# A change to a kernel

A Trainium2 kernel in Tile for eight cores. Each change is traced through the code before it is run; then its result is given, and at the end why.

## The inputs

From the reference program:

~~~python
D_MODEL = 1024
BATCH = 1
SEQ = 1024
DEPTH = 1
D_MIX = D_MODEL
M_HEADS = 4
M_DH = 96
M_W = M_HEADS * M_DH
M_CHUNK = 64
M_CONV = 4
A_HEADS = 6
A_KV = 2
A_DH = 64
A_W = A_HEADS * A_DH
A_KVW = A_KV * A_DH
WINDOW = 128
S_HEADS = 4
S_DH = 64
S_W = S_HEADS * S_DH
S_BLOCK = 128
EPS = 1e-6
SPLITS = (M_W, M_W, M_HEADS, M_HEADS, M_W,
          A_W, A_KVW, A_KVW, A_W,
          S_W, S_W, S_W, S_W)
N_IN = int(sum(SPLITS))
OFFSETS = tuple(int(o) for o in np.cumsum(SPLITS)[:-1])
kernel_name = "hymba_style_mlstm_swa_stickbreak"
_drawn_inputs = setup_float32
def setup_float32(seed: int = 0) -> dict:
    key = jax.random.key(0)
    ks = jax.random.split(key, 20)
    nrm = jax.random.normal
    f32 = jnp.float32
    d = D_MODEL
    return {
        "x": nrm(ks[0], (BATCH, SEQ, d), f32),
        "c": nrm(ks[1], (BATCH, d), f32),
        "w_mod": nrm(ks[2], (DEPTH, d, 3 * d), f32) * (0.5 * d ** -0.5),
        "b_mod": nrm(ks[3], (DEPTH, 3 * d), f32) * 0.02,
        "g_pre": 1.0 + 0.05 * nrm(ks[4], (DEPTH, d), f32),
        "g_post": 1.0 + 0.05 * nrm(ks[5], (DEPTH, d), f32),
        "w_in": nrm(ks[6], (DEPTH, d, N_IN), f32) * d ** -0.5,
        "m_conv_w": nrm(ks[7], (DEPTH, M_CONV, M_W), f32) * M_CONV ** -0.5,
        "m_conv_b": nrm(ks[8], (DEPTH, M_W), f32) * 0.02,
        "m_wq": nrm(ks[9], (DEPTH, M_HEADS, M_DH, M_DH), f32) * M_DH ** -0.5,
        "m_wk": nrm(ks[10], (DEPTH, M_HEADS, M_DH, M_DH), f32) * M_DH ** -0.5,
        "m_b_i": nrm(ks[11], (DEPTH, M_HEADS), f32) * 0.1,
        "m_b_f": 3.0 + 0.5 * nrm(ks[12], (DEPTH, M_HEADS), f32),
        "m_norm_g": 1.0 + 0.05 * nrm(ks[13], (DEPTH, M_W), f32),
        "m_skip": 1.0 + 0.05 * nrm(ks[14], (DEPTH, M_W), f32),
        "a_sinks": nrm(ks[15], (DEPTH, A_HEADS), f32) * 0.5,
        "w_out": nrm(ks[16], (DEPTH, D_MIX, d), f32) * D_MIX ** -0.5,
    }
def setup_float32(seed=0):
    import zlib
    import numpy as np
    out = dict(_drawn_inputs(seed))
    spreads = {}
    factors = {'g_post': 3.543,
     'm_conv_b': 7.75,
     'm_b_i': 200.0,
     'm_norm_g': 5.603,
     'm_skip': 8.0,
     'a_sinks': 140.601}
    for name, (base, spread) in spreads.items():
        noise = np.random.default_rng([zlib.crc32(name.encode()), seed]).standard_normal(out[name].shape)
        drawn = base * np.exp(spread * noise) if base else spread * noise
        out[name] = __import__('jax').numpy.asarray(drawn.astype(out[name].dtype))
    for name, factor in factors.items():
        out[name] = (out[name] * factor).astype(out[name].dtype)
    return out
def setup_inputs():
    return {k: jnp.asarray(v).astype(jnp.bfloat16) for k, v in setup_float32(0).items()}
~~~

## The kernel

This version passes the check below.

~~~python
import numpy as np
import ml_dtypes
import concourse.bass as bass
from concourse import masks
from concourse import mybir
from concourse.libnrt import PhysicalAddress, logical_to_physical_core_id
from concourse.kernels.custom_comms.operand import get_peer_info
BF = mybir.dt.bfloat16
F32 = mybir.dt.float32
ALU = mybir.AluOpType
ACTF = mybir.ActivationFunctionType
AX = mybir.AxisListType
CORES = ("core_a", "core_b", "hbm")
GROUPS = [list(range(8))]
EPS = 1e-6
SLOPES = [2.0 ** (-8.0 * (n + 1) / 6.0) for n in range(6)]
O_MU, O_MV, O_MI, O_MZ = 0, 384, 768, 776
O_AQ, O_AK, O_AV, O_AZ = 1160, 1544, 1672, 1800
O_SQ, O_SK, O_SV, O_SZ = 2184, 2440, 2696, 2952
def input_shard_spec():
    return {
        "w_mod": (None, CORES, None),
        "c": (None, CORES),
    }
def _peer(arm, r):
    logical = arm.logical - arm.logical % 8 + r
    d = PhysicalAddress.from_phys(logical_to_physical_core_id(logical, arm.node_id_4), node_id=arm.node_id_4)
    mask = get_peer_info(arm.pa, d).peer_dma_mask
    return d, mask, bin(mask).count("1")
def _tables():
    p = np.arange(128)
    tok = 2 * (p % 64) + p // 64
    perm = np.zeros((128, 128), np.float32)
    perm[p, tok] = 1.0
    trin = -(tok[:, None] >= tok[None, :]).astype(np.float32)
    smask = np.zeros((2, 128, 4, 128), np.float32)
    mmask = np.zeros((2, 128, 2, 128), np.float32)
    for h in range(2):
        t = 2 * p + h
        for b in range(2):
            s = 128 * b + tok
            smask[h, :, 1 - b] = np.where(s[:, None] < t[None, :], 0.0, -30000.0)
            mmask[h, :, b] = np.where(s[:, None] <= t[None, :], 0.0, -1e30)
        smask[h, :, 2] = smask[h, :, 0]
    f8 = np.ones((8, 144), np.float32)
    f8[:, 0:8] = np.eye(8)
    f8[:, 8:16] = np.triu(np.ones((8, 8)), 1)
    s2 = np.concatenate([tok, tok + 128])
    rel = (128 + tok[:, None] - s2[None, :]).astype(np.float32)
    ok = (rel >= 0) & (rel < 128)
    relt = np.zeros((2, 128, 256), np.float32)
    relt[0] = np.where(ok & (s2[None, :] >= 128), rel, 1e30)
    relt[1] = np.where(ok, rel, 1e30)
    flg = np.zeros((2, 128, 1), np.float32)
    flg[1] = 1.0
    return dict(
        trin=trin.astype(ml_dtypes.bfloat16), perm=perm, f8=f8,
        smask=smask.reshape(2, 128, 512).astype(ml_dtypes.bfloat16),
        mmask=mmask.reshape(2, 128, 256).astype(ml_dtypes.bfloat16),
        relt=relt.astype(ml_dtypes.bfloat16), flg=flg,
    )
def kernel(tc, ins, outs):
    nc = tc.nc
    V, A, P, T, SP = nc.vector, nc.scalar, nc.gpsimd, nc.tensor, nc.sync
    out = outs[0]
    tabs = {k: nc.inline_tensor(v, name="tab_" + k) for k, v in _tables().items()}
    pid = nc.partition_id()
    h = nc.snap(pid % 2, min_val=0, max_val=1)
    prv = nc.snap((pid + 7) % 8, min_val=0, max_val=7)
    nz = nc.snap((pid + 7) // 8, min_val=0, max_val=1)
    with tc.sbuf_pool(name="sb", bufs=1) as sb, tc.psum_pool(name="ps", bufs=1) as pp:
        def tile(shape, dt, name, bufs=1, tag=None):
            return sb.tile(shape, dt, name=name, tag=tag or name, bufs=bufs)
        cnt = [0]
        def pst(shape, dt=F32, tag="mm", bufs=None):
            cnt[0] += 1
            return pp.tile(shape, dt, name=f"{tag}{cnt[0]}", tag=tag, bufs=bufs or {"mm": 2, "x": 5, "acc": 1}[tag])
        def after(b, a):
            b, a = getattr(b, "ins", b), getattr(a, "ins", a)
            tc.add_manual_dep(b, a.name, mybir.DependencyInfo(mybir.DependencyClass.NoSync, mybir.DependencyReason.DATA), reason="order")
            return b
        ms = tc.manual_schedule()
        ms.__enter__()
        zer = tile([128, 128], BF, "zer")
        zer5 = tile([128, 512], BF, "zer5")
        V.memset(zer5[:], 0.0)
        V.memset(zer[:], 0.0)
        xb2 = tile([128, 2, 1024], BF, "xb2")
        rowsA = tile([32, 128], BF, "rowsA")
        ident_ = tile([128, 128], BF, "ident_")
        ident = ident_[:]
        negones_ = tile([128, 128], BF, "negones_")
        negones = negones_[:]
        V.memset(negones, -1.0)
        rowsG = tile([8, 128], BF, "rowsG")
        r8 = lambda ap: ap.rearrange("o (j p) -> (o j) p", p=128)
        ccol = tile([128, 1], BF, "ccol")
        wm = tile([128, 3072], BF, "wm")
        wmv = ins["w_mod"][0]
        trin_ = tile([128, 128], BF, "trin_")
        trin = trin_[:]
        A.dma_start(out=ccol[:], in_=ins["c"].rearrange("o p -> p o"))
        A.dma_start(out=wm[:, 0:1024], in_=wmv[:, 0:1024])
        A.dma_start(out=wm[:, 1024:2048], in_=wmv[:, 1024:2048])
        A.preload_act_table_set("silu_and_others")
        P.dma_start(out=rowsA[8:32], in_=r8(ins["b_mod"]))
        P.dma_start(out=rowsA[0:8], in_=r8(ins["g_pre"]))
        masks.make_identity(nc, ident)
        rowsB = tile([28, 96], BF, "rowsB")
        P.dma_start(out=rowsB[0:16], in_=ins["m_conv_w"][0].rearrange("k (g c) -> (k g) c", c=96))
        P.dma_start(out=rowsB[16:20], in_=ins["m_conv_b"].rearrange("o (g c) -> (o g) c", c=96))
        P.dma_start(out=rowsB[20:24], in_=ins["m_norm_g"].rearrange("o (g c) -> (o g) c", c=96))
        P.dma_start(out=rowsB[24:28], in_=ins["m_skip"].rearrange("o (g c) -> (o g) c", c=96))
        P.dma_start(out=rowsG[:], in_=r8(ins["g_post"]))
        wi = ins["w_in"][0].rearrange("(k p) c -> p k c", p=128)
        bulk = []
        def bulk_dma(o, i, depth=680000):
            size = 2 if o.dtype == BF else 4
            for n_ in o.shape:
                size *= n_
            d = SP.dma_start(out=o, in_=i)
            ahead = 0
            for d0, s0 in reversed(bulk):
                if ahead >= depth:
                    tc.add_manual_dep(d.ins, d0.ins.name, mybir.DependencyInfo(mybir.DependencyClass.Sync, mybir.DependencyReason.DATA), reason="bulk depth")
                    break
                ahead += s0
            bulk.append((d, size))
        def xload(b, who):
            xv = ins["x"][0, bass.ds(who * 128, 128)].rearrange("(t h) d -> h t d", h=2)
            for hh in range(2):
                bulk_dma(xb2[64 * hh:64 * hh + 64, b], xv[hh])
        xload(1, pid)
        xload(0, prv)
        def wload(name, c0, n, parts=2):
            w = tile([128, 8, n], BF, name)
            st = 8 // parts
            for a in range(parts):
                bulk_dma(w[:, st * a:st * a + st], wi[:, st * a:st * a + st, c0:c0 + n])
            return w
        bif = tile([128, 2, 4], BF, "bif")
        wG = wload("wG", O_MI, 8, 1)
        wS = wload("wS", O_SQ, 512, 8)
        flg = tile([128, 1], F32, "flg")
        bulk_dma(flg[:], tabs["flg"][bass.ds(nz, 1)].rearrange("o p c -> (o p) c"))
        f8 = tile([8, 144], F32, "f8")
        bulk_dma(f8[:], tabs["f8"][:, :])
        ident8, stril8, ones8 = f8[:, 0:8], f8[:, 8:16], f8[:, 16:144]
        erow = f8[:, 16:144]
        perm = tile([128, 128], F32, "perm")
        bulk_dma(perm[:], tabs["perm"][:, :])
        wMu = wload("wMu", O_MU, 384, 4)
        wqk = tile([96, 2, 4, 96], BF, "wqk")
        bulk_dma(wqk[:, 0], ins["m_wq"][0].rearrange("g d e -> d g e"))
        bulk_dma(wqk[:, 1], ins["m_wk"][0].rearrange("g d e -> d g e"))
        wMv = wload("wMn", O_MV, 384, 4)
        relt = tile([128, 256], BF, "relt")
        bulk_dma(relt[:], tabs["relt"][bass.ds(nz, 1)].rearrange("o p c -> (o p) c"))
        snk = tile([128, 6], BF, "snk")
        bulk_dma(snk[:], ins["a_sinks"][0:1, :].partition_broadcast(128).rearrange("p o f -> p (o f)"))
        mmask = tile([128, 2, 128], BF, "mmask")
        bulk_dma(mmask[:], tabs["mmask"][bass.ds(h, 1)].rearrange("o p (b t) -> (o p) b t", b=2))
        wA = wload("wA", O_AQ, 640, 4)
        wSv = wload("wSv", O_SV, 256, 2)
        bulk_dma(wm[:, 2048:3072], wmv[:, 2048:3072])
        wZm = wload("wZm", O_MZ, 384, 4)
        wZs = wload("wZs", O_SZ, 256, 2)
        wZa = wload("wZa", O_AZ, 384, 4)
        smask = tile([128, 4, 128], BF, "smask")
        bulk_dma(smask[:], tabs["smask"][bass.ds(h, 1)].rearrange("o p (b t) -> (o p) b t", b=4))
        bulk_dma(trin, tabs["trin"][:, :])
        wo = ins["w_out"][0]
        wo_as = tile([128, 5, 1024], BF, "wo_as")
        wo_m = tile([96, 4, 1024], BF, "wo_m")
        wov = wo[384:1024].rearrange("(b p) d -> p b d", p=128)
        wov2 = wo[0:384].rearrange("(g p) d -> p g d", p=96)
        for b in range(5):
            bulk_dma(wo_as[:, b:b + 1], wov[:, b:b + 1], 200000)
        for gg in range(4):
            bulk_dma(wo_m[:, gg:gg + 1], wov2[:, gg:gg + 1], 200000)
        mhalf = tile([128, 4], F32, "mhalf")
        V.memset(mhalf[:], -0.5)
        gmod = tile([128, 8], F32, "gmod")
        epsc = tile([128, 1], F32, "epsc")
        V.memset(epsc[:], EPS)
        onesr = tile([128, 128], F32, "onesr")
        V.memset(onesr[:], 1.0)
        onesb = tile([128, 128], BF, "onesb")
        V.memset(onesb[:], 1.0)
        vMs = tile([128, 8, 97], BF, "vMs")
        V.memset(vMs[:, :, 96:97], 1.0)
        moda = tile([128, 8, 16], F32, "moda")
        gMs, gMr = [tile([128, 8, 2], F32, n) for n in ("gMs", "gMr")]
        qkMs, qkMr = [tile([96, 8, 192], BF, n) for n in ("qkMs", "qkMr")]
        vMr = tile([128, 8, 97], BF, "vMr")
        qkSs, qkSr = [tile([64, 8, 192], BF, n) for n in ("qkSs", "qkSr")]
        vSs, vSr = [tile([128, 8, 40], F32, n) for n in ("vSs", "vSr")]
        ymS, ymr = [tile([96, 8, 64], BF, n) for n in ("ymS", "ymr")]
        ysS, ysr = [tile([128, 8, 64], BF, n) for n in ("ysS", "ysr")]
        shared = [moda, gMr, qkMr, vMr, qkSr, vSr, ymr, ysr]
        cc_ctx = tc.collective(replica_groups=GROUPS, shared_outs=[s_[:] for s_ in shared], sems=8)
        cc = cc_ctx.__enter__()
        def coll(k, out_ap, in_ap, **pat):
            inc = cc.remote_dma_broadcast_einops(out_ap, in_ap, remote_sem=cc.sems[k], **pat)
            trig = cc.last_trigger
            cc.wait_inc(cc.sems[k], inc, acquire=[out_ap])
            return trig
        A2A = dict(rearrange="R p S f -> S p R f")
        S = {}
        def keep_warm(n):
            if S.get("live") is not None:
                live = S["live"]
                for _ in range(n):
                    T.matmul(live, zer[:], zer5[:, 0:live.shape[1]], start=False, stop=False, skip_group_check=True)
                return
            warm = pst([128, 512], tag="acc")
            for _ in range(n):
                T.matmul(warm[:], zer[:], zer5[:], start=True, stop=True, skip_group_check=True)
        keep_warm(6)
        A.activation(ccol[:], ccol[:], ACTF.Silu)
        A.preload_act_table_set("natural_log_exp_and_others")
        tps = pst([128, 32], BF)
        T.transpose(tps[:], rowsA[:], ident[0:32, 0:32])
        colA = tile([128, 32], F32, "colA")
        V.tensor_copy(colA[:], tps[:])
        V.tensor_scalar(colA[:, 8:32], colA[:, 8:32], 0.125, None, ALU.mult)
        V.tensor_scalar(colA[:, 16:24], colA[:, 16:24], 0.125, None, ALU.add)
        mps = pst([128, 16])
        for j in range(16):
            T.matmul(mps[:, j:j + 1], wm[:, 128 * j:128 * (j + 1)], ccol[:], start=True, stop=True)
        junk = tile([128, 1024], BF, "junk")
        ssx = tile([128, 3], F32, "ssx")
        rx = tile([128, 2], F32, "rx")
        xn = tile([128, 2, 1024], BF, "xn")
        KD = 5
        xo = [pst([128, KD, 128], BF, tag="x"), pst([128, 8 - KD, 128], BF, tag="x")]
        tl = {1: [xo[k // KD][:, k % KD] for k in range(8)]}
        modm = tile([128, 16], F32, "modm")
        hT = tile([128, 8, 2, 128], BF, "hT")
        gs = tile([128, 8], F32, "gs")
        modf = tile([128, 16], F32, "modf")
        def norm1(b):
            if b == 0:
                A.activation(junk[:], xb2[:, b], ACTF.Square, accum_out=ssx[:, b:b + 1])
            else:
                A.activation(junk[:, 0:640], xb2[:, b, 0:640], ACTF.Square, accum_out=ssx[:, b:b + 1])
                V.scalar_tensor_tensor(junk[:, 640:1024], xb2[:, b, 640:1024], 1.0, xb2[:, b, 640:1024], ALU.mult, ALU.mult, accum_out=ssx[:, 2:3])
                V.tensor_tensor(ssx[:, b:b + 1], ssx[:, b:b + 1], ssx[:, 2:3], ALU.add)
            A.activation(rx[:, b:b + 1], ssx[:, b:b + 1], ACTF.Ln, bias=epsc[:], scale=1.0 / 1024)
            A.activation(rx[:, b:b + 1], rx[:, b:b + 1], ACTF.Exp, scale=-0.5)
        def norm2(b):
            V.tensor_scalar(xn[:, b], xb2[:, b], rx[:, b:b + 1], None, ALU.mult)
        def norm3(b, tiles):
            for k in range(8):
                T.transpose(tiles[k], xn[:, b, 128 * k:128 * (k + 1)], ident)
        def modulate(b, tiles, ks, act):
            for k in ks:
                if act:
                    A.activation(hT[:, k, b], tiles[k], ACTF.Identity, bias=modf[:, k:k + 1], scale=gs[:, k:k + 1])
                else:
                    V.tensor_scalar(hT[:, k, b], tiles[k], gs[:, k:k + 1], modf[:, k:k + 1], ALU.mult, ALU.add)
        V.tensor_tensor(modm[:], mps[:], colA[:, 8:24], ALU.add)
        norm1(1)
        tpb = pst([96, 28], BF)
        T.transpose(tpb[:], rowsB[:], ident[0:28, 0:28])
        tpg = pst([128, 8], BF)
        T.transpose(tpg[:], rowsG[:], ident[0:8, 0:8])
        keep_warm(2)
        cdiag = tile([96, 4, 4, 96], BF, "cdiag")
        def cdiags(gg):
            P.tensor_tensor(cdiag[:, gg], ident[0:96, 0:96].unsqueeze(1).to_broadcast([96, 4, 96]), cw[:, gg].unsqueeze(2).to_broadcast([96, 4, 96]), ALU.mult)
        coll(0, moda[:], modm[:], repeat="R p f -> S p R f")
        P.dma_start(out=bif[:, 0], in_=ins["m_b_i"][0:1, :].partition_broadcast(128).rearrange("p o f -> p (o f)"))
        P.dma_start(out=bif[:, 1], in_=ins["m_b_f"][0:1, :].partition_broadcast(128).rearrange("p o f -> p (o f)"))
        V.tensor_scalar(xn[:, 1], xb2[:, 1], rx[:, 1:2], None, ALU.mult)
        colB = tile([96, 28], F32, "colB")
        V.tensor_copy(colB[:], tpb[:])
        V.tensor_scalar(colB[:, 20:24], colB[:, 20:24], 0.5, None, ALU.mult)
        V.tensor_scalar(colB[:, 24:28], colB[:, 24:28], 0.25, None, ALU.mult)
        cw = colB[:, 0:16].rearrange("p (k g) -> p g k", k=4)
        colG = tile([128, 8], BF, "colG")
        V.tensor_copy(colG[:], tpg[:])
        norm3(1, tl[1])
        norm1(0)
        cdiags(0)
        keep_warm(5)
        V.tensor_reduce(modf[:], moda[:].rearrange("p r f -> p f r"), AX.X, ALU.add)
        V.tensor_tensor(gs[:], modf[:, 8:16], colA[:, 0:8], ALU.mult)
        modulate(1, tl[1], range(0, KD), False)
        modulate(1, tl[1], range(KD, 8), True)
        def proj(ps, lhs, rhs):
            for k in range(8):
                T.matmul(ps, lhs(k), rhs(k), start=(k == 0), stop=(k == 7))
        own = lambda k: hT[:, k, 1]
        both = lambda k: hT[:, k].rearrange("p b t -> p (b t)")
        gh = lambda ap: ap.rearrange("p (g h) f -> p g h f", h=2)
        hU = tile([128, 8, 2, 66], BF, "hU")
        def prev_t():
            xp = [pst([128, KD, 128], BF, tag="x"), pst([128, 8 - KD, 128], BF, tag="x")]
            tl[0] = [xp[k // KD][:, k % KD] for k in range(8)]
            norm3(0, tl[0])
        def g_proj():
            psg = pst([128, 8])
            proj(psg[:], own, lambda k: wG[:, k])
            gsrc = psg[:].rearrange("p (q g) -> p g q", q=2).unsqueeze(2).to_broadcast([128, 4, 2, 2])
            bsrc = bif[:].rearrange("p q g -> p g q").unsqueeze(2).to_broadcast([128, 4, 2, 2])
            V.tensor_tensor(gh(gMs[:]), gsrc, bsrc, ALU.add)
            coll(1, gMr[:], gMs[:], **A2A)
        def mv_proj():
            S["n"] = psn = pst([128, 384])
            proj(psn[:], own, lambda k: wMv[:, k])
        def mv_evict():
            A.copy(gh(vMs[:])[:, :, 0, 0:96], S["n"][:].rearrange("p (g w) -> p g w", g=4))
        def hu_own():
            V.tensor_copy(hU[:, :, :, 2:66], hT[:, :, 1].rearrange("p k (q t) -> p k q t", q=2))
        def prev_d():
            modulate(0, tl[0], range(0, KD), False)
        def prev_a():
            modulate(0, tl[0], range(KD, 8), True)
        def hu_halo():
            V.tensor_scalar(hU[:, :, :, 0:2], hT[:, :, 0].rearrange("p k (q t) -> p k q t", q=2)[:, :, :, 62:64], flg[:], None, ALU.mult)
        qkv = qkSs[:].rearrange("p (b e h) f -> p b e h f", e=2, h=2)
        def sq_proj():
            S["sq"] = psq_ = pst([128, 2, 128], tag="x")
            for b in range(2):
                proj(psq_[:, b], lambda k: wS[:, k, 128 * b:128 * b + 128], own)
        def sk_proj():
            S["sk"] = psk_ = pst([128, 2, 128], tag="x")
            for b in range(2):
                proj(psk_[:, b], lambda k: wS[:, k, 256 + 128 * b:256 + 128 * b + 128], own)
        def sq_evict():
            for e in range(2):
                rows = slice(64 * e, 64 * e + 64)
                A.copy(qkv[:, :, e, :, 128:192], S["sq"][rows].rearrange("p b (h t) -> p b h t", h=2))
        def sk_evict():
            for e in range(2):
                rows = slice(64 * e, 64 * e + 64)
                V.tensor_scalar(qkv[:, :, e, 0, 0:128], S["sk"][rows], 0.125, None, ALU.mult)
            V.tensor_copy(gh(qkSs[:])[:, :, 1, 0:128], gh(qkSs[:])[:, :, 0, 0:128])
            coll(4, qkSr[:], qkSs[:], **A2A)
        def sv_proj():
            S["sv"] = psv = pst([128, 256])
            proj(psv[:], own, lambda k: wSv[:, k])
        def sv_evict():
            A.copy(gh(vSs[:, :, 0:32].bitcast(BF)), S["sv"][:].rearrange("p (g w) -> p g w", g=4).unsqueeze(2).to_broadcast([128, 4, 2, 64]))
            coll(5, vSr[:], vSs[:], **A2A)
        def g_gate():
            gps = pst([128, 8])
            for j in range(8):
                T.matmul(gps[:, j:j + 1], wm[:, 2048 + 128 * j:2048 + 128 * (j + 1)], ccol[:], start=True, stop=True)
            V.tensor_tensor(vSs[:, :, 32:40], gps[:].unsqueeze(1).to_broadcast([128, 8, 8]), colA[:, 24:32].unsqueeze(1).to_broadcast([128, 8, 8]), ALU.add)
        NP = 4
        PW = 1024 // NP
        zts = [tile([128, 7, PW], BF, f"zt{q}", tag=("wS", "zt1", "zt2", "zt3")[q]) for q in range(NP)]
        yf = tile([8, 128], F32, "yf")
        yc = tile([8, 128], F32, "yc")
        li = tile([8, 128], F32, "li")
        nlf = tile([8, 128], F32, "nlf")
        nB = tile([8, 128], F32, "nB")
        av_ = tile([8, 128], F32, "av_")
        Mg = tile([8, 128], F32, "Mg")
        nBh = tile([8, 64], F32, "nBh")
        Mh = tile([8, 64], F32, "Mh")
        blk = tile([8, 8, 64], F32, "blk")
        msc = tile([1, 9], F32, "msc")
        mm_ = tile([8, 64], F32, "mm_")
        Mrow = tile([128, 4, 128], F32, "Mrow")
        acol = tile([128, 12], F32, "acol")
        emn = tile([128, 4], F32, "emn")
        argd = tile([128, 2, 4, 128], F32, "argd", tag="xn")
        half_t = lambda ap: ap.rearrange("r (t q) -> r q t", q=2)[:, bass.ds(h, 1), :].rearrange("r o t -> r (o t)")
        def gate0():
            S["g"] = gps = pst([8, 2, 128])
            for q in range(2):
                T.matmul(gps[:, q], gMr[:, :, q], perm[:], start=True, stop=True)
        def gate1():
            gps = S["g"]
            A.activation(yc[:], gps[:, 1], ACTF.Exp, scale=-1.0)
            A.activation(yc[:], yc[:], ACTF.Ln, bias=1.0)
            V.tensor_scalar(yf[:], gps[:, 1], -1.0, None, ALU.mult)
            V.tensor_copy(li[:], gps[:, 0])
            V.memset(msc[:, 0:1], 0.0)
        def gate2():
            V.scalar_tensor_tensor(nlf[:], yf[:], 40.0, yc[:], ALU.max, ALU.min)
            V.tensor_tensor_scan(nB[:], ones8, nlf[:], 0.0, ALU.mult, ALU.add)
            ops_ = pst([8, 1])
            T.matmul(ops_[:], stril8, nB[:, 127:128], start=True, stop=True)
            V.scalar_tensor_tensor(av_[:], nB[:], ops_[:], li[:], ALU.add, ALU.add)
            V.tensor_tensor_scan(Mg[:], ones8, av_[:], -1e30, ALU.mult, ALU.max)
            V.tensor_scalar(nBh[:], half_t(nB[:]), ops_[:], None, ALU.add)
        def gate3():
            mps1 = pst([1, 8])
            T.matmul(mps1[:], Mg[:, 127:128], ident8, start=True, stop=True)
            V.tensor_tensor_scan(msc[:, 1:9], ones8[0:1, 0:8], mps1[:], 0.0, ALU.mult, ALU.max)
        def gate4():
            mps2 = pst([8, 1])
            T.matmul(mps2[:], msc[:, 0:8], onesr[0:1, 0:1], start=True, stop=True)
            V.tensor_scalar(Mh[:], half_t(Mg[:]), mps2[:], None, ALU.max)
            V.tensor_tensor(mm_[:], Mh[:], nBh[:], ALU.subtract)
        def gate5():
            V.tensor_tensor(blk[:], Mh[:].unsqueeze(1).to_broadcast([8, 8, 64]), ident8.unsqueeze(2).to_broadcast([8, 8, 64]), ALU.mult)
            mrp = pst([128, 8, 64])
            T.matmul(mrp[:].rearrange("p r t -> p (r t)"), erow[:, 0:128], blk[:].rearrange("p r t -> p (r t)"), start=True, stop=True)
            aps = pst([128, 16])
            for q in range(2):
                T.matmul(aps[64 * q:64 * q + 64, 0:8], av_[:].rearrange("r (t q) -> r q t", q=2)[:, q], ident8, start=True, stop=True)
                T.matmul(aps[64 * q:64 * q + 64, 8:12], mm_[:], ident8.rearrange("k (i q) -> k q i", q=2)[:, q], start=True, stop=True)
            A.copy(Mrow[:].rearrange("p i t -> p (i t)"), mrp[:].rearrange("p r t -> p (r t)"))
            V.tensor_copy(acol[:], aps[:, 0:12])
            V.tensor_scalar(emn[:], acol[:, 8:12], -1.0, 40.0, ALU.mult, ALU.min)
        def gate6():
            for b in range(2):
                V.scalar_tensor_tensor(argd[:, b], Mrow[:], -1.0, mmask[:, b].unsqueeze(1).to_broadcast([128, 4, 128]), ALU.mult, ALU.add)
        uT = tile([96, 4, 3, 66], BF, "uT")
        cu = tile([96, 4, 128], BF, "cu")
        cue = tile([96, 4, 128], F32, "cue")
        U = {}
        def u_head(gg):
            if gg % 2 == 0:
                U[gg // 2] = pst([96, 2, 2, 66], tag="x")
            proj(U[gg // 2][:, gg % 2], lambda k: wMu[:, k, 96 * gg:96 * gg + 96], lambda k: hU[:, k])
        def u_evict(b):
            A.copy(uT[:, 2 * b:2 * b + 2, 0:2], U[b][:])
        def u_shift():
            V.tensor_copy(uT[:, :, 2, 0:65], uT[:, :, 0, 1:66])
        def conv(b):
            if b == 0:
                U["c"] = psc = pst([96, 4, 128])
                T.matmul(psc[:], rowsB[:], ident[0:28, 16:20].unsqueeze(2).to_broadcast([28, 4, 128]), start=True, stop=False, skip_group_check=True)
            psc = U["c"]
            for gg in (2 * b, 2 * b + 1):
                for kk in range(4):
                    o = 2 + (kk - 3) // 2
                    c = (kk + 1) % 2
                    T.matmul(psc[:, gg], cdiag[:, gg, kk], uT[:, gg, c:c + 2, o:o + 64], start=False, stop=(kk == 3), skip_group_check=True)
        def conv_act():
            A.activation(cue[:], U["c"][:], ACTF.Tanh, scale=0.5)
        def conv_fin():
            V.scalar_tensor_tensor(cu[:], cue[:], 1.0, U["c"][:], ALU.add, ALU.mult)
        def qk_mm():
            U["q"] = pst([96, 4, 128])
            U["k"] = pst([96, 4, 128])
            for gg in range(4):
                T.matmul(U["q"][:, gg], wqk[:, 0, gg], cu[:, gg], start=True, stop=True)
            for gg in range(4):
                T.matmul(U["k"][:, gg], wqk[:, 1, gg], cu[:, gg], start=True, stop=True)
        def qk_evict():
            A.activation(gh(qkMs[:])[:, :, :, 128:192], U["q"][:].rearrange("p g (h t) -> p g h t", h=2), ACTF.Identity, scale=float(0.5 * 96 ** -0.5))
        def qk_evict2():
            V.tensor_scalar(gh(qkMs[:])[:, :, 0, 0:128], U["k"][:], 0.5, None, ALU.mult)
            V.tensor_copy(gh(qkMs[:])[:, :, 1, 0:128], gh(qkMs[:])[:, :, 0, 0:128])
            coll(3, qkMr[:], qkMs[:], **A2A)
        LAY = (
            ((7, 0, 384, 128), (6, 128, 384, 128), (5, 256, 256, 256)),
            ((4, 0, 256, 256), (2, 256, 128, 256)),
            ((2, 0, 384, 128), (3, 128, 128, 384)),
            ((1, 0, 0, 512),),
            ((0, 0, 0, 512),),
        )
        OFF = {7: (0, 128), 6: (128, 128), 5: (256, 256), 4: (512, 256), 2: (768, 384), 3: (1152, 384), 1: (1536, 512), 0: (2048, 512)}
        WHERE = {}
        for b_, ent in enumerate(LAY):
            for j_, o_, c_, n_ in ent:
                WHERE.setdefault(j_, []).append((b_, o_, c_, n_))
        spb = tile([128, 2560], BF, "spb")
        atb = tile([128, 2560], BF, "atb")
        spt = {j: spb[:, o:o + n] for j, (o, n) in OFF.items()}
        att = {j: atb[:, o:o + n] for j, (o, n) in OFF.items()}
        X = {}
        accs = tile([128, 2, 512], BF, "accs")
        p76 = tile([128, 128], BF, "p76")
        vS2 = tile([128, 8, 2, 64], BF, "vS2")
        def st_z(b):
            X[b] = x_ = pst([128, 512], tag="x")
            if b == 0:
                T.matmul(x_[:], ident, smask[:].rearrange("p b t -> p (b t)"), start=True, stop=False, skip_group_check=True)
            elif b <= 2:
                T.matmul(x_[:], zer[:], zer5[:], start=True, stop=False, skip_group_check=True)
            for j, o, c, n in LAY[b]:
                T.matmul(x_[:, o:o + n], qkSr[:, j, 0:128], qkSr[:, c // 64:(c + n) // 64, 128:192], start=(b > 2), stop=False, skip_group_check=True)
                if b > 0 and c == 128 * (j // 2):
                    T.matmul(x_[:, o:o + 128], ident, smask[:, 1 - j % 2], start=False, stop=False, skip_group_check=True)
        def st_sp(b):
            A.activation(spb[:, 512 * b:512 * b + 512], X[b][:], ACTF.Softplus)
        def suffix_mm(j, lhs, rhs, c0):
            for b, o, c, n in WHERE[j]:
                lo = max(c, c0)
                if lo < c + n:
                    T.matmul(X[b][:, o + lo - c:o + n], lhs, rhs[:, lo - c0:c + n - c0], start=False, stop=False, skip_group_check=True)
        def st_t(b):
            if b == 0:
                for j in (7, 6, 5):
                    suffix_mm(j, trin, spt[j], 128 * (j // 2))
                suffix_mm(6, negones, spt[7], 384)
                suffix_mm(5, negones, p76[:], 384)
            elif b == 1:
                suffix_mm(4, trin, spt[4], 256)
                suffix_mm(4, negones, spt[5], 256)
                suffix_mm(4, negones, p76[:], 384)
            elif b == 2:
                for j in (3, 2):
                    suffix_mm(j, trin, spt[j], 128)
                    suffix_mm(j, negones, accs[:, 0, 256:512], 256)
                suffix_mm(2, negones, spt[3], 128)
            elif b == 3:
                suffix_mm(1, trin, spt[1], 0)
                suffix_mm(1, negones, accs[:, 1, 128:512], 128)
            else:
                suffix_mm(0, trin, spt[0], 0)
                suffix_mm(0, negones, accs[:, 1, 128:512], 128)
                suffix_mm(0, negones, spt[1], 0)
        def st_acc(gi):
            if gi == 0:
                V.tensor_tensor(p76[:], spt[7], spt[6], ALU.add)
            elif gi == 1:
                V.tensor_tensor(accs[:, 0, 256:512], spt[5], spt[4], ALU.add)
                V.tensor_tensor(accs[:, 0, 384:512], accs[:, 0, 384:512], p76[:], ALU.add)
            else:
                V.tensor_tensor(accs[:, 1, 128:512], spt[3], spt[2], ALU.add)
                V.tensor_tensor(accs[:, 1, 256:512], accs[:, 1, 256:512], accs[:, 0, 256:512], ALU.add)
        def st_a(b):
            A.activation(atb[:, 512 * b:512 * b + 512], X[b][:], ACTF.Exp)
        def st_v(gi):
            if gi == 0:
                S["av"] = pst([128, 512], tag="acc")
                S["live"] = S["av"][:]
                T.matmul(S["av"][:], zer[:], zer5[:], start=True, stop=False, skip_group_check=True)
            for j in ((7, 6, 5, 4), (3, 2), (1, 0))[gi]:
                T.matmul(S["av"][:, 128 * (j // 2):512], vS2[:, j].rearrange("p d c -> p (d c)"), att[j], start=False, stop=(j == 0), skip_group_check=True)
            if gi == 2:
                S["live"] = None
        def tab_sp():
            A.preload_act_table_set("softplus")
        def tab_exp():
            A.preload_act_table_set("exp_and_others")
        def vm_send():
            V.tensor_copy(gh(vMs[:])[:, :, 1, 0:96], gh(vMs[:])[:, :, 0, 0:96])
            coll(2, vMr[:], vMs[:], **A2A)
        def zt_clear(q):
            P.memset(zts[q][:], 0.0)
        def st_vdup():
            P.tensor_copy(vS2[:], vSr[:, :, 0:32].bitcast(BF).unsqueeze(2).to_broadcast([128, 8, 2, 64]))
        def st_out():
            A.activation(ysS[:].rearrange("p r t -> p (r t)"), S["av"][:], ACTF.Copy, scale=0.5)
            coll(7, ysr[:], ysS[:], **A2A)
        Pm = {}
        ssm = tile([128, 4], F32, "ssm")
        dab = tile([128, 4], F32, "dab")
        jk2 = tile([128, 4, 96], F32, "jk2")
        hn = tile([128, 4, 96], BF, "hn")
        ec = tile([128, 6], F32, "ec")
        def ml_d(j):
            S["D", j] = D = tile([128, 128], BF, f"D{j}")
            A.activation(D[:], argd[:, j % 2, j // 2], ACTF.Exp, bias=acol[:, j:j + 1])
        def ml_f(i):
            if i == 0:
                V.tensor_tensor(ec[:].rearrange("p (i b) -> p i b", b=2), acol[:, 0:6].rearrange("p (i b) -> p i b", b=2), Mrow[:, 1:4, 0:1].to_broadcast([128, 3, 2]), ALU.subtract)
                A.activation(ec[:], ec[:], ACTF.Exp)
            n = 384 - 128 * i
            S["F", i] = F = tile([128, n], F32, f"F{i}")
            A.activation(F[:], Mrow[:].rearrange("p i t -> p (i t)")[:, 512 - n:512], ACTF.Exp, bias=Mrow[:, i + 1, 0:1], scale=-1.0)
        def ml_p(j):
            i = j // 2
            c0 = 128 * i
            n = 512 - c0
            ps = pst([128, 512], tag="x")
            T.matmul(ps[:, 0:n], qkMr[:, j, 0:128], qkMr[:, c0 // 64:8, 128:192], start=True, stop=True)
            Pm[j] = tile([128, 512], BF, f"Pm{j}")
            V.tensor_tensor(Pm[j][:, c0:c0 + 128], ps[:, 0:128], S["D", j][:], ALU.mult)
            if n > 128:
                V.scalar_tensor_tensor(Pm[j][:, c0 + 128:512], ps[:, 128:n], ec[:, j:j + 1], S["F", i][:], ALU.mult, ALU.mult)
        def ml_num(i):
            if i == 0:
                S["num"] = pst([128, 4, 97], tag="acc")
                S["live"] = S["num"][:].rearrange("p i c -> p (i c)")
                T.matmul(S["live"], zer[:], zer5[:, 0:388], start=True, stop=False, skip_group_check=True)
            num = S["num"]
            for j in range(2 * i + 2):
                T.matmul(num[:, i], Pm[j][:, 128 * i:128 * i + 128], vMr[:, j], start=False, stop=(j == 2 * i + 1), skip_group_check=True)
            if i == 3:
                S["live"] = None
        def ml_norm():
            num = S["num"]
            A.activation(jk2[:], num[:, :, 0:96], ACTF.Square)
            V.tensor_reduce(ssm[:], jk2[:], AX.X, ALU.add)
        def ml_norm2():
            num = S["num"]
            V.tensor_copy(dab[:], num[:, :, 96])
            V.scalar_tensor_tensor(dab[:], dab[:], -1.0, dab[:], ALU.mult, ALU.max)
            V.tensor_tensor(dab[:], dab[:], emn[:], ALU.max)
            V.tensor_tensor(dab[:], dab[:], dab[:], ALU.mult)
            V.tensor_scalar(dab[:], dab[:], EPS, None, ALU.mult)
        def ml_norm3():
            V.scalar_tensor_tensor(ssm[:], ssm[:], 1.0 / 96, dab[:], ALU.mult, ALU.add)
            P.tensor_tensor(ssm[:], ssm[:], mhalf[:, 0:4], ALU.pow)
        def ml_out():
            V.tensor_tensor(hn[:], S["num"][:, :, 0:96], ssm[:].unsqueeze(2).to_broadcast([128, 4, 96]), ALU.mult)
        def ml_out2():
            hps = pst([96, 4, 128], BF)
            for i in range(4):
                T.transpose(hps[:, i], hn[:, i], ident)
            V.tensor_copy(ymS[:].rearrange("p r t -> p (r t)"), hps[:].rearrange("p i t -> p (i t)"))
            coll(6, ymr[:], ymS[:], **A2A)
        qA = tile([128, 3, 128], BF, "qA")
        kA = tile([128, 2, 256], BF, "kA")
        avN = tile([128, 2, 128], BF, "avN")
        snf = tile([128, 6], F32, "snf")
        Sf = tile([128, 6, 256], F32, "Sf", tag="wMu")
        mx = tile([128, 6], F32, "mx")
        sbias = tile([128, 6, 256], F32, "sbias")
        ngm = tile([128, 6], F32, "ngm")
        es = tile([128, 6], F32, "es")
        Pa = tile([128, 6, 256], BF, "Pa")
        sums = tile([128, 6], F32, "sums")
        PT = tile([128, 6, 2, 128], BF, "PT", tag="wSv")
        ya = tile([128, 3, 128], BF, "ya")
        def sw_q():
            S["swq"] = psq = pst([128, 3, 128])
            for b in range(3):
                proj(psq[:, b], lambda k: wA[:, k, 128 * b:128 * b + 128], own)
        def sw_qe():
            A.activation(qA[:], S["swq"][:], ACTF.Identity, scale=0.125)
        def sw_k():
            S["swk"] = psk = pst([128, 256])
            proj(psk[:], lambda k: wA[:, k, 384:512], both)
        def sw_ke():
            for kv in range(2):
                V.tensor_copy(kA[64 * kv:64 * kv + 64, kv], S["swk"][64 * kv:64 * kv + 64])
            for kv in range(2):
                V.tensor_copy(kA[64 - 64 * kv:128 - 64 * kv, kv], kA[64 * kv:64 * kv + 64, kv])
        def sw_v():
            S["swv"] = psav = pst([128, 2, 128])
            for b in range(2):
                proj(psav[:, b], lambda k: hT[:, k, b], lambda k: wA[:, k, 512:640])
        def sw_ve():
            A.activation(avN[:], S["swv"][:], ACTF.Copy, scale=0.5)
        def sw_s(n):
            b, e = n // 2, n % 2
            ps = pst([128, 256])
            rows = slice(64 * e, 64 * e + 64)
            T.matmul(ps[:], qA[rows, b], kA[rows, n // 3], start=True, stop=True)
            V.tensor_tensor_reduce(Sf[:, n], ps[:], sbias[:, n], 1.0, snf[:, n:n + 1], ALU.add, ALU.max, mx[:, n:n + 1])
        def sw_b(n):
            P.tensor_scalar(sbias[:, n], relt[:], float(-SLOPES[n]), None, ALU.mult)
        def sw_max0():
            V.tensor_copy(snf[:], snk[:])
        def sw_max2():
            V.tensor_scalar(ngm[:], mx[:], -1.0, None, ALU.mult)
            V.tensor_tensor(es[:], snf[:], mx[:], ALU.subtract)
        def sw_e(a):
            for n in range(3 * a, 3 * a + 3):
                A.activation(Pa[:, n], Sf[:, n], ACTF.Exp, bias=ngm[:, n:n + 1], accum_out=sums[:, n:n + 1])
            if a:
                A.activation(es[:], es[:], ACTF.Exp)
        def sw_n():
            V.tensor_tensor(sums[:], sums[:], es[:], ALU.add)
            V.reciprocal(sums[:], sums[:])
        def sw_t(b):
            S["tp", b] = tp = pst([128, 2, 2, 128], BF)
            for e in range(2):
                for kb in range(2):
                    T.transpose(tp[:, e, kb], Pa[:, 2 * b + e, 128 * kb:128 * kb + 128], ident)
        def sw_te(b):
            V.tensor_copy(PT[:, 2 * b:2 * b + 2], S["tp", b][:])
        yan = tile([128, 6, 64], BF, "yan")
        def sw_v2():
            psa = pst([128, 6, 64])
            for n in range(6):
                kv = n // 3
                for kb in range(2):
                    T.matmul(psa[:, n], PT[:, n, kb], avN[:, kb, 64 * kv:64 * kv + 64], start=(kb == 0), stop=(kb == 1))
            S["psa"] = psa
        def sw_y():
            V.tensor_tensor(yan[:], S["psa"][:], sums[:].unsqueeze(2).to_broadcast([128, 6, 64]), ALU.mult)
        def sw_o():
            S["ya"] = psb = pst([128, 3, 128], BF, tag="acc")
            for b in range(3):
                T.transpose(psb[:, b], yan[:, 2 * b:2 * b + 2].rearrange("p n d -> p (n d)"), ident)
        zM = tile([96, 4, 128], BF, "zM")
        zA = tile([128, 3, 128], BF, "zA")
        zS = tile([128, 2, 128], BF, "zS")
        skc = tile([96, 4, 128], BF, "skc")
        ngz = tile([96, 4, 128], BF, "ngz")
        skz = tile([96, 4, 128], BF, "skz")
        ym = tile([96, 4, 128], BF, "ym")
        ys = tile([128, 2, 128], BF, "ys")
        def z_proj(name, shape, w, n, m):
            S[name] = ps = pst(shape, tag="x")
            for b in range(n):
                proj(ps[:, b], lambda k: w[:, k, m * b:m * b + m], own)
        def z_act(name, shape):
            S[name, "e"] = e = tile(shape, F32, name + "e")
            A.activation(e[:], S[name][:], ACTF.Tanh, scale=0.5)
        def z_fin(name, z):
            V.scalar_tensor_tensor(z[:], S[name, "e"][:], 1.0, S[name][:], ALU.add, ALU.mult)
        def sk_pre():
            P.tensor_tensor(skc[:], cu[:], colB[:, 24:28].unsqueeze(2).to_broadcast([96, 4, 128]), ALU.mult)
        def ya_fin():
            V.tensor_tensor(ya[:], S["ya"][:], zA[:], ALU.mult)
        def emn_exp():
            A.activation(emn[:], emn[:], ACTF.Exp)
        def ym_pre():
            V.tensor_tensor(skz[:], skc[:], zM[:], ALU.mult)
            V.tensor_tensor(ngz[:], zM[:], colB[:, 20:24].unsqueeze(2).to_broadcast([96, 4, 128]), ALU.mult)
        def ym_fin():
            V.tensor_tensor(ym[:], ymr[:].rearrange("p (g h) t -> p g (h t)", h=2), ngz[:], ALU.mult)
            V.tensor_tensor(ym[:], ym[:], skz[:], ALU.add)
        def ys_fin():
            for e in range(2):
                rows = slice(64 * e, 64 * e + 64)
                yv = ysr[rows].rearrange("p (b e h) t -> p b e h t", e=2, h=2)[:, :, e]
                V.tensor_tensor(ys[rows].rearrange("p b (h t) -> p b h t", h=2), yv, zS[rows].rearrange("p b (h t) -> p b h t", h=2), ALU.mult)
        ggc = tile([128, 8], F32, "ggc")
        ggr = tile([128, 1024], F32, "ggr")
        ggd = tc.dram_tile([1024], F32, name="ggd")
        def gg_pre():
            V.tensor_reduce(gmod[:], vSr[:, :, 32:40].rearrange("p r f -> p f r"), AX.X, ALU.add)
            P.tensor_tensor(ggc[:], gmod[:], colG[:], ALU.mult)
        def gg_dma():
            SP.dma_start(out=ggd[:].rearrange("(j p) -> p j", p=128), in_=ggc[:])
            SP.dma_start(out=ggr[:], in_=ggd[:].unsqueeze(0).partition_broadcast(128).rearrange("p o f -> p (o f)"))
        fin = tile([128, 1024], BF, "fin")
        so = tile([128, 3], F32, "so")
        ro = tile([128, 1], F32, "ro")
        yg = tile([128, 1024], F32, "yg", tag="wm")
        first = [True, True]
        def o_alloc():
            S["po"] = [pst([128, 512], tag="x") for _ in range(2)]
        def out_mm(items, halves, last):
            po = S["po"]
            for half in halves:
                for n_, (l, r) in enumerate(items):
                    T.matmul(po[half][:], l, r[:, 512 * half:512 * half + 512], start=first[half], stop=(last and n_ == len(items) - 1), skip_group_check=True)
                    first[half] = False
        def o_m(halves=(0, 1), last=False):
            out_mm([(ym[:, gg], wo_m[:, gg]) for gg in range(4)], halves, last)
        def o_s(halves=(0, 1), last=False):
            out_mm([(ys[:, b], wo_as[:, 3 + b]) for b in range(2)], halves, last)
        def o_a(halves=(0, 1), last=False):
            out_mm([(ya[:, b], wo_as[:, b]) for b in range(3)], halves, last)
        def zM_proj():
            z_proj("zM", [96, 4, 128], wZm, 4, 96)
        def zS_proj():
            z_proj("zS", [128, 2, 128], wZs, 2, 128)
        def zA_proj():
            z_proj("zA", [128, 3, 128], wZa, 3, 128)
        def zM_act():
            z_act("zM", [96, 4, 128])
        def zS_act():
            z_act("zS", [128, 2, 128])
        def zA_act():
            z_act("zA", [128, 3, 128])
        def zM_fin():
            z_fin("zM", zM)
        def zS_fin():
            z_fin("zS", zS)
        def zA_fin():
            z_fin("zA", zA)
        norm2(0)
        g_proj()
        hu_own()
        cdiags(1)
        sq_proj()
        prev_t()
        prev_d()
        prev_a()
        hu_halo()
        sk_proj()
        sq_evict()
        sk_evict()
        gate0()
        gate1()
        tab_exp()
        u_head(0)
        u_head(1)
        cdiags(2)
        u_evict(0)
        gate2()
        u_head(2)
        cdiags(3)
        gate3()
        u_head(3)
        u_evict(1)
        u_shift()
        gate4()
        sw_b(0)
        sw_b(1)
        sw_b(2)
        sw_b(3)
        sw_b(4)
        sw_b(5)
        conv(0)
        conv(1)
        conv_act()
        gate5()
        mv_proj()
        mv_evict()
        conv_fin()
        qk_mm()
        qk_evict()
        qk_evict2()
        vm_send()
        sw_max0()
        gate6()
        sw_k()
        sw_ke()
        sw_q()
        sw_qe()
        ml_f(0)
        ml_d(0)
        ml_d(1)
        sw_s(0)
        sw_s(1)
        ml_f(1)
        ml_d(2)
        ml_d(3)
        sw_s(2)
        g_gate()
        sv_proj()
        sv_evict()
        sw_s(3)
        zM_proj()
        zM_act()
        sw_s(4)
        sw_s(5)
        sw_max2()
        ml_p(0)
        ml_p(1)
        zM_fin()
        ml_f(2)
        ml_d(4)
        ml_d(5)
        ml_d(6)
        ml_d(7)
        zS_proj()
        zS_act()
        ml_p(2)
        ml_p(3)
        sw_e(0)
        sw_e(1)
        zS_fin()
        ml_num(0)
        ml_num(1)
        zA_proj()
        zA_act()
        ml_p(4)
        ml_p(5)
        ml_p(6)
        ml_p(7)
        ml_num(2)
        ml_num(3)
        emn_exp()
        tab_sp()
        st_vdup()
        ml_norm2()
        ml_norm()
        ml_norm3()
        zA_fin()
        sw_n()
        st_z(0)
        st_sp(0)
        st_z(1)
        st_sp(1)
        st_z(2)
        st_sp(2)
        ml_out()
        ml_out2()
        st_z(3)
        st_sp(3)
        st_z(4)
        st_sp(4)
        tab_exp()
        sk_pre()
        ym_pre()
        st_acc(0)
        sw_v()
        sw_ve()
        sw_t(0)
        sw_te(0)
        st_t(0)
        st_t(1)
        st_a(0)
        st_acc(1)
        sw_t(1)
        sw_te(1)
        st_t(2)
        st_a(1)
        st_a(2)
        st_acc(2)
        sw_t(2)
        sw_te(2)
        st_t(3)
        st_a(3)
        st_t(4)
        st_a(4)
        sw_v2()
        sw_y()
        gg_pre()
        gg_dma()
        st_v(0)
        st_v(1)
        st_v(2)
        st_out()
        sw_o()
        zt_clear(0)
        zt_clear(1)
        zt_clear(2)
        zt_clear(3)
        ya_fin()
        ym_fin()
        o_alloc()
        keep_warm(4)
        o_m()
        o_a((0, 1))
        ys_fin()
        o_s((0,), True)
        po = S["po"]
        o_s((1,), True)
        A.activation(junk[:, 0:512], po[0][:], ACTF.Square, scale=1.0 / 32, accum_out=so[:, 0:1])
        V.tensor_scalar(so[:, 2:3], so[:, 0:1], EPS, None, ALU.add)
        V.tensor_tensor(yg[:, 0:512], po[0][:], ggr[:, 0:512], ALU.mult)
        A.activation(junk[:, 512:1024], po[1][:], ACTF.Square, scale=1.0 / 32, accum_out=so[:, 1:2])
        V.tensor_tensor(ro[:], so[:, 2:3], so[:, 1:2], ALU.add)
        P.tensor_tensor(ro[:], ro[:], mhalf[:, 0:1], ALU.pow)
        V.tensor_tensor(yg[:, 512:1024], po[1][:], ggr[:, 512:1024], ALU.mult)
        for q in range(NP):
            cs = slice(PW * q, PW * q + PW)
            V.scalar_tensor_tensor(fin[:, cs], yg[:, cs], ro[:], xb2[:, 1, cs], ALU.mult, ALU.add)
        cc_ctx.__exit__(None, None, None)
        ms.__exit__(None, None, None)
        with tc.collective(replica_groups=GROUPS, shared_outs=[z_[:] for z_ in zts], sems=NP) as cf:
            for arm in tc.SwitchCoreId([mybir.EngineType.Pool], n=128):
                r = arm.logical % 8
                if r != 0:
                    d, mask, _ = _peer(arm, 0)
                    for q in range(NP):
                        cf.remote_dma(zts[q][:, r - 1], fin[:, PW * q:PW * q + PW], remote_sem=cf.sems[q], pid=d.pnc, routing_id=d.rid, dma_engine_mask=mask)
                else:
                    cf.wait_entry_barrier(synchronizes=[])
                    total = sum(_peer(arm, q)[2] for q in range(1, 8))
                    for q in range(NP):
                        cf.wait_inc(cf.sems[q], total, acquire=[zts[q][:]])
        ov = out[0].rearrange("(r t h) d -> h t r d", r=8, h=2)
        for q in range(NP):
            cs = slice(PW * q, PW * q + PW)
            if q % 2 == 0:
                cs2 = slice(PW * q, PW * q + 2 * PW)
                SP.dma_start(out=ov[0][:, 0, cs2], in_=fin[0:64, cs2])
                A.dma_start(out=ov[1][:, 0, cs2], in_=fin[64:128, cs2])
            SP.dma_start(out=ov[0][:, 1:8, cs], in_=zts[q][0:64])
            A.dma_start(out=ov[1][:, 1:8, cs], in_=zts[q][64:128])
~~~

## The check

Each version is built for the chip and then run in the instruction-level simulator with its race detector on. The run must end, and the outputs must be finite and agree with the reference within bounds. A version can fail by a data race, a semaphore race, a deadlock, NaN or inf, wrong values, a read of memory that it has not written, or a refusal by the build. The simulator fills memory that was never written with NaN and refuses most reads of bytes that still belong to an earlier tile. Tile gives a tile its slot at its first write; tiles of one tag take their slots in the order in which the code first writes them, while other ready work may be reordered; a deadlock over slots is found when the kernel is built.

## Change 1, to the kernel above

~~~diff
--- before.py
+++ after.py
@@ -627,7 +627,7 @@
             for kv in range(2):
                 V.tensor_copy(kA[64 * kv:64 * kv + 64, kv], S["swk"][64 * kv:64 * kv + 64])
             for kv in range(2):
-                V.tensor_copy(kA[64 - 64 * kv:128 - 64 * kv, kv], kA[64 * kv:64 * kv + 64, kv])
+                P.tensor_copy(kA[64 - 64 * kv:128 - 64 * kv, kv], kA[64 * kv:64 * kv + 64, kv])
         def sw_v():
             S["swv"] = psav = pst([128, 2, 128])
             for b in range(2):
@@ -700,8 +700,8 @@
         def emn_exp():
             A.activation(emn[:], emn[:], ACTF.Exp)
         def ym_pre():
-            V.tensor_tensor(skz[:], skc[:], zM[:], ALU.mult)
-            V.tensor_tensor(ngz[:], zM[:], colB[:, 20:24].unsqueeze(2).to_broadcast([96, 4, 128]), ALU.mult)
+            P.tensor_tensor(skz[:], skc[:], zM[:], ALU.mult)
+            P.tensor_tensor(ngz[:], zM[:], colB[:, 20:24].unsqueeze(2).to_broadcast([96, 4, 128]), ALU.mult)
         def ym_fin():
             V.tensor_tensor(ym[:], ymr[:].rearrange("p (g h) t -> p g (h t)", h=2), ngz[:], ALU.mult)
             V.tensor_tensor(ym[:], ym[:], skz[:], ALU.add)
@@ -792,11 +792,11 @@
         conv(0)
         conv(1)
         conv_act()
-        gate5()
         mv_proj()
         mv_evict()
         conv_fin()
         qk_mm()
+        gate5()
         qk_evict()
         qk_evict2()
         vm_send()
~~~

### Trace

1. The hunks.
   - Hunk 1: in `sw_ke`, the second loop's `kA` half-to-half copy moves from `V` to `P`. It touches SBUF tile `kA` only.
   - Hunk 2: `ym_pre` moves both products from `V` to `P`. It touches `skz`, `skc`, `zM`, `ngz` and `colB`, all SBUF.
   - Hunk 3: the `gate5()` call moves from before `mv_proj()` to after `qk_mm()`. It touches PSUM tag "mm" (2 slots, one bank each) and `Mrow`, `acol`, `emn`, `blk`.

2. Hunk 1, operands. The first loop on `V` reads `S["swk"]` (PSUM) and writes `kA[0:64, 0]` and `kA[64:128, 1]`. The moved copies are kv=0, `kA[64:128, 0]` from `kA[0:64, 0]`, and kv=1, `kA[0:64, 1]` from `kA[64:128, 1]`. Both sides are SBUF bf16, so the Trainium skill's PSUM page, which bars GpSimd from PSUM, is not violated. Could the copy read before `V` has written? Both accesses are on the tracked tile `kA`, so Tile inserts the semaphore, and `sw_s` gets its edges the same way. Input and output start partitions differ; no printed line refuses that. The two copies touch different `kv` slices and neither reads what the other wrote.

3. Hunk 2. `skc` is written by `sk_pre` on `P` immediately before, over the same 96 partitions, so each partition's reader sits on the partition of its writer, and Tile tracks the tile as well. `zM` comes from `zM_fin` on `V`, and `colB` is written early. `ym_fin` on `V` reads `skz` and `ngz` much later and waits by dependency. All operands are SBUF, and multiplication is a plain elementwise operation that `sk_pre` already issues on `P`. This hunk closes.

4. Hunk 3, values. `gate5` needs `Mh`, `av_` and `mm_`, finished in `gate4`. Its outputs `Mrow`, `acol` and `emn` are first read in `gate6` and `ml_f(0)`, both still after the new place. So no unwritten read arises. The remaining question is whether the "mm" slots still turn over.

5. The old order. `conv(0)` gives `U["c"]` one slot, and `gate5` gives `mrp` the other. `aps` then needs `mrp` to leave. `mrp`'s only reader is `A.copy(Mrow...)`. It is written after the aps matmuls, but it runs on another engine and depends only on `mrp`. ACT can reach it, so the slot frees. `psn` then follows `aps` after `V.tensor_copy(acol[:], ...)`. `conv_fin` and `mv_evict` free both slots for `qk_mm`. Hence a reader written later is acceptable as long as it depends on nothing stuck itself and nothing stuck precedes it on its own engine.

6. The new order, slots one at a time.
   - `U["c"]` holds one slot and `psn` takes the other.
   - `mv_evict` on ACT releases `psn`; `conv_act` and `conv_fin` release `U["c"]`.
   - `qk_mm` fills both slots: `U["q"]` in one, `U["k"]` in the other, each [96, 4, 128] fp32, 2048 bytes per partition.
   - `gate5` on `T` then writes `mrp`, a third tile. It needs `U["q"]` or `U["k"]` released.

7. Who releases them? `U["q"]` is read only by `qk_evict`, an `A.activation`. `U["k"]` is read only by the `V.tensor_scalar` in `qk_evict2`. Both calls come after `gate5()`.
   - ACT order: `A.copy(Mrow..., mrp...)`, then `qk_evict`.
   - DVE order: `blk` product, `V.tensor_copy(acol[:], aps...)`, `emn`, then `qk_evict2`.

8. Is there a way out? `A.copy` waits for the `mrp` matmul. That matmul waits for a slot. `U["q"]`'s slot waits for `qk_evict`, which stands behind `A.copy` on ACT. `U["k"]`'s slot waits for `qk_evict2`, which stands behind the `acol` copy, and that needs `aps`, which stands behind `mrp` on `T`. Both releases close into a cycle. The "x" and "acc" tags have their own slots and cannot help.

9. Could the builder lift `qk_evict` over the copy? It would be ready, and an ordinary priority scheduler could do so. This block is entered with `ms = tc.manual_schedule()` / `ms.__enter__()`, and the long hand-placed call list is meaningful only if each engine keeps the written order. Under that order no lift occurs. This is the only soft point, since the body of `manual_schedule` is not printed.

10. Weighing. Hunks 1 and 2 stay within SBUF with tracked dependencies. Hunk 3 makes the first write of `mrp` require the release of `U["q"]` or `U["k"]`, each queued behind an instruction that needs `gate5`'s own PSUM tiles. The cycle does not depend on timing and would be met at build, before any value is computed. The forecast is a deadlock over the "mm" slots.

Verdict before the run: it deadlocks (chance of passing: 6 in 100).

### Result

The version deadlocked.

~~~text
concourse.bass_interp.DeadlockException: Deadlock detected!
Tile mm25_655 (needed by I-656, InstMatmult from kernel.py::403) is waiting for a slot of tag 'mm' of pool 'ps' (bufs=2); all of that tag's slots are held by mm23_644, mm24_645.
If the tiles on a line above must be live at the same time, raise bufs= for their tag or give some of them another tag.
Core 0, ins I-658, InstMatmult from kernel.py::406 deadlocked waiting for instruction I-656, InstMatmult from kernel.py::403 to start in instruction I-658
Core 0, ins I-659, InstMatmult from kernel.py::407 deadlocked waiting for instruction I-656, InstMatmult from kernel.py::403 to start in instruction I-659
Core 0, ins I-659, InstMatmult from kernel.py::407 deadlocked waiting for instruction I-658, InstMatmult from kernel.py::406 to start in instruction I-659
Core 0, ins I-660, InstMatmult from kernel.py::406 deadlocked waiting for instruction I-659, InstMatmult from kernel.py::407 to start in instruction I-660
Core 0, ins I-660, InstMatmult from kernel.py::406 deadlocked waiting for instruction I-656, InstMatmult from kernel.py::403 to start in instruction I-660
Core 0, ins I-661, InstMatmult from kernel.py::407 deadlocked waiting for instruction I-660, InstMatmult from kernel.py::406 to start in instruction I-661
Core 0, ins I-661, InstMatmult from kernel.py::407 deadlocked waiting for instruction I-656, InstMatmult from kernel.py::403 to start in instruction I-661
Core 0, ins I-662, InstTensorCopy from kernel.py::408 deadlocked waiting for instruction I-656, InstMatmult from kernel.py::403 to complete in instruction I-662
Core 0, ins I-663, InstTensorCopy from kernel.py::409 deadlocked waiting for instruction I-659, InstMatmult from kernel.py::407 to complete in instruction I-663
Core 0, ins I-663, InstTensorCopy from kernel.py::409 deadlocked waiting for instruction I-661, InstMatmult from concourse/ker
~~~

## Trying a fix

Steps 6 to 8 found it: mm25_655 is `mrp`, needed by I-656; mm23_644 and mm24_645 are `U["q"]` and `U["k"]`. The message ends cut off within I-663. Both evictions must precede `gate5()`; placing it after `qk_evict2()` keeps it behind `qk_mm()`.

~~~diff
--- before.py
+++ after.py
@@ -797,7 +797,7 @@
         conv_fin()
         qk_mm()
-        gate5()
         qk_evict()
         qk_evict2()
+        gate5()
         vm_send()
         sw_max0()
~~~

Both "mm" slots are released by readers written before `gate5()`, so `mrp` and `aps` each find a slot, and `sw_k` and `sw_q` follow once the `Mrow` and `acol` copies are done. `gate6` still reads `Mrow` later. The remaining risk is a fault the deadlock hid: the partition-shifting `kA` copies on `P`, or the `ym_pre` products there. Their byte ranges are disjoint and their tiles tracked, so a pass is likely. Chance of passing: 88 in 100.

The patched version passed the check.

The run confirms that the wait is gone and that no second fault showed on this check; it was not run on a chip. The patch cures the fault and keeps `gate5()` behind `qk_mm()`, but gives up its place ahead of the two evictions. "Both evictions must precede `gate5()`" is too strong: after `qk_evict()` alone, `mrp` and then `aps` could likely pass through one slot. No run tested the two moves to `P` alone.

## Why change 1 failed

By the check text, a tile gets its slot at its first write, so, when all of the tag's slots are held, at least one must be freed before that write, here by readers that can run before it. Before the change, `U["c"]` held one "mm" slot, and `mrp` then `aps` passed through the other, freed by `A.copy(Mrow...)`, which had nothing stuck ahead of it on ACT. That ACT and DVE keep the written order under `manual_schedule`, whose body is not printed, is read from the deadlock itself.

On a chip. The build stops while the instructions are being ordered, so no program exists and nothing reaches a chip.

The trace in hindsight. The forecast was right, and steps 6 to 8 decided it. Two details of step 4 are false. One is "`acol` and `emn` are first read in `gate6` and `ml_f(0)`" as far as `emn` goes: outside `gate5`, it is first read in `emn_exp`; that call is later still, so the conclusion stands. The other is that `av_` is finished in `gate4`: it is written in `gate2`, which is earlier, so nothing turns on it. Step 9 rested on the unprinted body of `manual_schedule`; the deadlock settles that `qk_evict` was not lifted over the copy. Hunks 1 and 2 of change 1 stay in the patched version and passed with it.

To carry over. When a call that allocates tiles of a shared tag is moved past another under a manual schedule, count the tag's slots at the first write of each new tile. If all are held, check that at least one holder has no read or write left that waits, directly or through any chain of data dependencies, engine orders, first-write order within a tag and waits for slots, for an instruction that needs the new tile.
